# Expert-output row layout in DRAM, routing index preparation, and the final combine-and-normalise tail across the engines

A Trainium2 kernel in raw Bass, reviewed for correctness before it was run.

## The reference

~~~python
import jax, jax.numpy as jnp
from jax import lax
import numpy as np
D_MODEL = 1024
BATCH = 1
SEQ = 1024
DEPTH = 1
DEC_BATCH = 1
DEC_SEQ = 32
PAST_LEN = 128
CHUNK = 64
D_POOL = 512
N_POOL_GROUPS = 4
POOL_GROUP = D_POOL // N_POOL_GROUPS
POOL_WINDOWS = (2, 4, 8, 16)
POOL_HIST = max(POOL_WINDOWS) - 1
D_CONV = 512
CONV_WIDTH = 31
CONV_HIST = CONV_WIDTH - 1
N_EXPERT_GROUPS = 4
EXPERTS_PER_GROUP = 8
TOP_K_INNER = 2
D_EXPERT = 256
IN_COLS = D_POOL + 2 * D_CONV + 2 * D_MODEL
RMS_EPS = 1e-6
LN_EPS = 1e-5
kernel_name = "gated_pool_conformer_hiermoe_stream"
def rmsnorm(x, g):
    xf = x.astype(jnp.float32)
    y = xf * lax.rsqrt(jnp.mean(xf * xf, axis=-1, keepdims=True) + RMS_EPS)
    return (y * g.astype(jnp.float32)).astype(x.dtype)
def pool_mixer(u, hist, past, w_grp, scale):
    B, L, _ = u.shape
    seq = jnp.concatenate([hist.astype(u.dtype), u], axis=1).astype(jnp.float32)
    cs = jnp.pad(jnp.cumsum(seq, axis=1), ((0, 0), (1, 0), (0, 0)))
    t = jnp.arange(L, dtype=jnp.float32)
    means = []
    for gi, w in enumerate(POOL_WINDOWS):
        c0, c1 = gi * POOL_GROUP, (gi + 1) * POOL_GROUP
        end = cs[:, POOL_HIST + 1:POOL_HIST + 1 + L, c0:c1]
        start = cs[:, POOL_HIST + 1 - w:POOL_HIST + 1 - w + L, c0:c1]
        cnt = jnp.minimum(jnp.float32(w), past + t + 1.0)
        means.append((end - start) / cnt[None, :, None])
    mean = jnp.stack(means, axis=2)
    diff = mean - u.astype(jnp.float32).reshape(B, L, N_POOL_GROUPS, POOL_GROUP)
    y = jnp.einsum('blgc,gcd->blgd', diff.astype(u.dtype), w_grp).reshape(B, L, D_POOL)
    return y * scale
def conv_module(v, hist, w_dw, b_dw, ln_g, ln_b):
    seq = jnp.concatenate([hist.astype(v.dtype), v], axis=1)
    y = lax.conv_general_dilated(seq, w_dw[:, None, :], window_strides=(1,), padding='VALID',
                                 dimension_numbers=('NWC', 'WIO', 'NWC'),
                                 feature_group_count=D_CONV)
    yf = (y + b_dw).astype(jnp.float32)
    mu = jnp.mean(yf, axis=-1, keepdims=True)
    var = jnp.mean(jnp.square(yf - mu), axis=-1, keepdims=True)
    yn = (yf - mu) * lax.rsqrt(var + LN_EPS) * ln_g.astype(jnp.float32) + ln_b.astype(jnp.float32)
    return jax.nn.silu(yn).astype(v.dtype)
def hier_moe(h, w_rg, b_rg, w_re, b_re, w_gate, w_up, w_down):
    B, L, _ = h.shape
    hf = h.reshape(B * L, D_MODEL)
    lg = (hf @ w_rg).astype(jnp.float32) + b_rg.astype(jnp.float32)
    pg = jax.nn.softmax(lg, axis=-1)
    g_top = jnp.argmax(lg, axis=-1)
    p_sel = jnp.take_along_axis(pg, g_top[:, None], axis=-1)[:, 0]
    le = ((hf @ w_re).astype(jnp.float32) + b_re.astype(jnp.float32)).reshape(-1, N_EXPERT_GROUPS, EXPERTS_PER_GROUP)
    le_sel = jnp.take_along_axis(le, g_top[:, None, None], axis=1)[:, 0]
    top_v, top_i = lax.top_k(le_sel, TOP_K_INNER)
    w2 = jax.nn.softmax(top_v, axis=-1) * p_sel[:, None]
    combine = jnp.sum(jax.nn.one_hot(top_i, EXPERTS_PER_GROUP, dtype=jnp.float32) * w2[..., None], axis=1)
    y = jnp.zeros((B * L, D_MODEL), jnp.float32)
    for g in range(N_EXPERT_GROUPS):
        cg = combine * (g_top == g).astype(jnp.float32)[:, None]
        a = jnp.einsum('td,edf->tef', hf, w_gate[g])
        b = jnp.einsum('td,edf->tef', hf, w_up[g])
        act = (jax.nn.silu(a) * b) * cg[..., None]
        y = y + jnp.einsum('tef,efd->td', act, w_down[g]).astype(jnp.float32)
    return y.astype(h.dtype).reshape(B, L, D_MODEL)
def layer(x, pool_hist, conv_hist, past, p):
    h = rmsnorm(x, p['g_mix'])
    z = h @ p['w_in']
    o = 0
    u_pool = z[..., o:o + D_POOL]; o += D_POOL
    ga = z[..., o:o + D_CONV]; o += D_CONV
    gb = z[..., o:o + D_CONV]; o += D_CONV
    gate_pool = z[..., o:o + D_MODEL]; o += D_MODEL
    gate_conv = z[..., o:o + D_MODEL]
    v = ga * jax.nn.sigmoid(gb)
    y_pool = pool_mixer(u_pool, pool_hist, past, p['w_pool_grp'], p['pool_scale']) @ p['w_pool_out']
    y_conv = conv_module(v, conv_hist, p['w_dw'], p['b_dw'], p['ln_g'], p['ln_b']) @ p['w_conv_out']
    merged = jax.nn.sigmoid(gate_pool) * y_pool + jax.nn.sigmoid(gate_conv) * y_conv
    x = x + merged @ p['w_out']
    x = x + hier_moe(rmsnorm(x, p['g_ffn']), p['w_rg'], p['b_rg'], p['w_re'], p['b_re'],
                     p['w_gate'], p['w_up'], p['w_down'])
    new_pool = jnp.concatenate([pool_hist.astype(u_pool.dtype), u_pool], axis=1)[:, -POOL_HIST:]
    new_conv = jnp.concatenate([conv_hist.astype(v.dtype), v], axis=1)[:, -CONV_HIST:]
    return x, new_pool, new_conv
def setup_inputs(seed: int = 0) -> dict:
    key = jax.random.key(seed)
    ks = jax.random.split(key, 24)
    n = lambda k, s, sc: jax.random.normal(k, s, jnp.float32) * sc
    G, E, F = N_EXPERT_GROUPS, EXPERTS_PER_GROUP, D_EXPERT
    return {
        'x_prompt': n(ks[0], (BATCH, SEQ, D_MODEL), 1.0),
        'x_sample': n(ks[1], (DEC_BATCH, DEC_SEQ, D_MODEL), 1.0),
        'state_pool': n(ks[2], (DEPTH, DEC_BATCH, POOL_HIST, D_POOL), 1.0),
        'state_conv': n(ks[3], (DEPTH, DEC_BATCH, CONV_HIST, D_CONV), 0.5),
        'g_mix': 1.0 + n(ks[4], (DEPTH, D_MODEL), 0.05),
        'w_in': n(ks[5], (DEPTH, D_MODEL, IN_COLS), D_MODEL ** -0.5),
        'w_pool_grp': n(ks[6], (DEPTH, N_POOL_GROUPS, POOL_GROUP, POOL_GROUP), POOL_GROUP ** -0.5),
        'pool_scale': 1.0 + n(ks[7], (DEPTH, D_POOL), 0.1),
        'w_pool_out': n(ks[8], (DEPTH, D_POOL, D_MODEL), D_POOL ** -0.5),
        'w_dw': n(ks[9], (DEPTH, CONV_WIDTH, D_CONV), CONV_WIDTH ** -0.5),
        'b_dw': n(ks[10], (DEPTH, D_CONV), 0.02),
        'ln_g': 1.0 + n(ks[11], (DEPTH, D_CONV), 0.05),
        'ln_b': n(ks[12], (DEPTH, D_CONV), 0.02),
        'w_conv_out': n(ks[13], (DEPTH, D_CONV, D_MODEL), D_CONV ** -0.5),
        'w_out': n(ks[14], (DEPTH, D_MODEL, D_MODEL), D_MODEL ** -0.5),
        'g_ffn': 1.0 + n(ks[15], (DEPTH, D_MODEL), 0.05),
        'w_rg': n(ks[16], (DEPTH, D_MODEL, G), D_MODEL ** -0.5),
        'b_rg': n(ks[17], (DEPTH, G), 0.01),
        'w_re': n(ks[18], (DEPTH, D_MODEL, G * E), D_MODEL ** -0.5),
        'b_re': n(ks[19], (DEPTH, G * E), 0.01),
        'w_gate': n(ks[20], (DEPTH, G, E, D_MODEL, F), D_MODEL ** -0.5),
        'w_up': n(ks[21], (DEPTH, G, E, D_MODEL, F), D_MODEL ** -0.5),
        'w_down': n(ks[22], (DEPTH, G, E, F, D_MODEL), F ** -0.5),
        'g_final': 1.0 + n(ks[23], (D_MODEL,), 0.05),
    }
def reference(x_prompt, x_sample, state_pool, state_conv, g_mix, w_in, w_pool_grp, pool_scale, w_pool_out,
              w_dw, b_dw, ln_g, ln_b, w_conv_out, w_out, g_ffn, w_rg, b_rg, w_re, b_re, w_gate, w_up, w_down,
              g_final):
    xp, xs = x_prompt, x_sample
    Bp = x_prompt.shape[0]
    npp, ncp, nps, ncs = [], [], [], []
    for l in range(DEPTH):
        p = {'g_mix': g_mix[l], 'w_in': w_in[l], 'w_pool_grp': w_pool_grp[l], 'pool_scale': pool_scale[l],
             'w_pool_out': w_pool_out[l], 'w_dw': w_dw[l], 'b_dw': b_dw[l], 'ln_g': ln_g[l], 'ln_b': ln_b[l],
             'w_conv_out': w_conv_out[l], 'w_out': w_out[l], 'g_ffn': g_ffn[l], 'w_rg': w_rg[l], 'b_rg': b_rg[l],
             'w_re': w_re[l], 'b_re': b_re[l], 'w_gate': w_gate[l], 'w_up': w_up[l], 'w_down': w_down[l]}
        zp = jnp.zeros((Bp, POOL_HIST, D_POOL), xp.dtype)
        zc = jnp.zeros((Bp, CONV_HIST, D_CONV), xp.dtype)
        xp, pp, cp = layer(xp, zp, zc, 0, p)
        xs, ps, cs = layer(xs, state_pool[l], state_conv[l], PAST_LEN, p)
        npp.append(pp); ncp.append(cp); nps.append(ps); ncs.append(cs)
    y_prompt = rmsnorm(xp, g_final)
    y_sample = rmsnorm(xs, g_final)
    new_pool_prompt = jnp.stack(npp, axis=0)
    new_conv_prompt = jnp.stack(ncp, axis=0)
    new_pool_sample = jnp.stack(nps, axis=0)
    new_conv_sample = jnp.stack(ncs, axis=0)
    return (y_prompt, y_sample, new_pool_prompt, new_conv_prompt, new_pool_sample, new_conv_sample)
_drawn_inputs = setup_inputs
def setup_inputs(seed=0):
    import zlib
    import numpy as np
    out = dict(_drawn_inputs(seed))
    spreads = {}
    factors = {'ln_b': 4.574, 'b_re': 3.455, 'b_rg': 5.94}
    for name, (base, spread) in spreads.items():
        noise = np.random.default_rng([zlib.crc32(name.encode()), seed]).standard_normal(out[name].shape)
        drawn = base * np.exp(spread * noise) if base else spread * noise
        out[name] = __import__('jax').numpy.asarray(drawn.astype(out[name].dtype))
    for name, factor in factors.items():
        out[name] = (out[name] * factor).astype(out[name].dtype)
    return out
~~~

## The kernel before

This version passed the check below.

Parts that the change does not touch are left out, as marked.

~~~python
from contextlib import ExitStack
import concourse.bass as bass
from concourse import mybir
ACT = mybir.ActivationFunctionType
ALU = mybir.AluOpType
AX = mybir.AxisListType
F32 = mybir.dt.float32
F32R = mybir.dt.float32r
BF16 = mybir.dt.bfloat16
U32 = mybir.dt.uint32
I32 = mybir.dt.int32
P = 128
D = 1024
KD = D // P
SEQ = 1024
DEC = 32
LN_W = 272
T = SEQ + DEC
TILES = (T + P - 1) // P
LAST = T - (TILES - 1) * P
XS, XN = 4, 3
CH = T // 3
CHUNKS = 3
D_POOL = 512
D_CONV = 512
GR = D_POOL // P
PH = 15
CW = 31
HIST = CW - 1
UW = PH + SEQ + PH + DEC
VW = HIST + SEQ + HIST + DEC
CWID = SEQ + HIST + DEC
G = 4
E = 8
GE = G * E
F = 256
KF = F // P
NR = G + GE
CAP = 104
PASSES = (T + CAP - 1) // CAP
NOWHERE = 1.0e6
WB = 4
RMS_EPS = 1e-6
LN_EPS = 1e-5
def build(nc, I, O):
    with ExitStack() as ctx:
        def sem(name):
            return ctx.enter_context(nc.semaphore(name))
# ... lines 49 to 61 left out
        HT = KD * T
# ... lines 63 to 72 left out
        U = at("U", [P, GR, UW], F32, r_uv)
        V = at("V", [P, GR, VW], F32, r_uv + GR * UW * 4)
        C = at("C", [P, GR, CWID], F32, r_uv)
# ... lines 76 to 93 left out
        M = at("M", [P, KD, T], F32, r_m)
        x1 = at("x1", [P, TILES, D], F32, r_m)
        S = at("S", [P, 2, T], F32, r_s)
# ... lines 97 to 118 left out
        L = at("L", [P, TILES, NR], F32, r_w + 21792)
# ... lines 120 to 164 left out
        A = const("A", [P, TILES, GE], BF16)
# ... lines 166 to 170 left out
        X = at("X", [P, 4, D], F32, r_h + 49152)
        Y = [at(f"Y{u}", [P, D], F32, o) for u, o in enumerate((r_uv + 24576, r_uv + 28672, r_s + 4352, r_wo))]
        XT = at("XT", [P, 2, KD, P], F32, r_yp + 24576)
# ... lines 174 to 177 left out
        AT = at("AT", [P, KF, P], F32, r_w + 6144)
# ... lines 179 to 194 left out
        H2 = nc.dram_tensor("H2", (T, D), F32, kind="Internal").ap()
        YK = nc.dram_tensor("YK", (2 * T, D), F32, kind="Internal").ap()
        ps = ctx.enter_context(nc.psum_tensor("ps", [P, 8, 512], F32))
# ... lines 198 to 276 left out
        s_yD = sem("s_yD")
        s_gc = sem("s_gc")
        s_f1 = sem("s_f1")
        s_gfin = sem("s_gfin")
        s_fq = sem("s_fq")
        s_fs = sem("s_fs")
        s_fr = sem("s_fr")
        s_fa = sem("s_fa")
        s_fo = sem("s_fo")
        s_tri = sem("s_tri")
        s_ct = sem("s_ct")
        s_wl = [sem(f"s_wl{u}") for u in range(WB)]
        s_xg = [sem(f"s_xg{u}") for u in range(4)]
        s_ys = [sem(f"s_ys{u}") for u in range(WB)]
        s_yy = [sem(f"s_yy{t}") for t in range(TILES)]
        s_fx = sem("s_fx")
        w_in_v = I["w_in"][0].rearrange("(k p) m -> p k m", p=P)
        xp = I["x_prompt"][0]
        block = ctx.enter_context(nc.Block())
        def x_rows(t):
            return (xp[t * P:(t + 1) * P, :], P) if t < TILES - 1 else (I["x_sample"][0], LAST)
        def wait(eng, s, v):
            if not isinstance(v, int) or v > 0:
                eng.wait_ge(s, v)
        def groups(eng, step, p):
            for i in range(2):
                for u in range(WB):
                    step(p, i, u)
            with eng.Fori(2, GE // WB - 1) as i:
                for u in range(WB):
                    step(p, i, u)
            for u in range(WB):
                step(p, GE // WB - 1, u)
        def rounds(eng, one):
# ... lines 311 to 313 left out
            with eng.If(n > 1):
                with eng.Fori(1, n) as p:
                    one(p)
            return n
        def runs(c, hist):
            a, b = c * CH, (c + 1) * CH
# ... lines 320 to 323 left out
            if b > SEQ:
                s = max(a, SEQ)
                out.append((s - a, 2 * hist + s, b - s))
            return out
        def turned(t, q, n):
            bank = (2 * t if t < 3 else 6) + q
            return ps[:, bank, :].rearrange("p (k t) -> p k t", k=4)[:, :, 0:n]
        NU, NV = GR, 2 * GR
        NG = NU + NV
        NB = NG + 1
        NC = NB + 2 * KD
        NP = NC + 2 * KD
        GATE_P = D_POOL + 2 * D_CONV
        GATE_C = GATE_P + D
        A_TAPS = 11
        B_TAPS = (3, 2)
        assert A_TAPS + sum(B_TAPS) * KD // 2 == CW
        w_po_v = I["w_pool_out"][0].rearrange("(k p) m -> p k m", p=P)
        w_co_v = I["w_conv_out"][0].rearrange("(k p) m -> p k m", p=P)
        w_out_v = I["w_out"][0].rearrange("(k p) m -> p k m", p=P)
        LN_PIECES = [(a, min(LN_W, CWID - a)) for a in range(0, CWID, LN_W)]
        BIAS, LN_G, LN_B, SCALE = 0, GR, 2 * GR, 3 * GR
        @block.sync
        def _(sp):
            def first_weights(s):
                sp.dma_start(w_raw[:, s], w_in_v[:, :, s * P:(s + 1) * P]).then_inc(s_w[s], 16)
            for t in range(TILES):
                src, n = x_rows(t)
                if t >= XS:
                    sp.wait_ge(s_xn, t - XS + 1)
                sp.dma_start(xs[0:n, t % XS, :], src).then_inc(s_x[t % XS], 16)
                if t == 0:
                    sp.dma_start(g_mix_b[:], I["g_mix"][0].partition_broadcast(P)).then_inc(s_const, 16)
                if t in (2, 3):
                    first_weights(t - 2)
                if t == XS:
                    for q, v in enumerate(("b_dw", "ln_g", "ln_b", "pool_scale")):
                        sp.dma_start(vec_in[q * GR:(q + 1) * GR, :],
                                     I[v][0].rearrange("(g p) -> g p", p=P)).then_inc(s_hist, 16)
# ... lines 363 to 392 left out
                    j = 2 * i + jj - 1
                    panel(NC - 2 + 2 * j, 1, GATE_C - P + j * P)
                    panel(NC - 1 + 2 * j, 0, j * P - P, w_co_v, GR)
                wo_quarter(0, i)
            wo_quarter(1, 1)
            sp.wait_ge(s_free[0], (NP + 1) // 2)
            sp.dma_start(g_ffn_b[:], I["g_ffn"][0].partition_broadcast(P)).then_inc(s_rc, 16)
            sp.dma_start(w_r[:, :, 0:G], I["w_rg"][0].rearrange("(p c) g -> p c g", p=P)).then_inc(s_rc, 16)
            sp.dma_start(w_r[:, :, G:NR], I["w_re"][0].rearrange("(p c) g -> p c g", p=P)).then_inc(s_rc, 16)
            sp.dma_start(b_r[:, 0:G], I["b_rg"][0].partition_broadcast(P)).then_inc(s_rc, 16)
            sp.dma_start(b_r[:, G:NR], I["b_re"][0].partition_broadcast(P)).then_inc(s_rc, 16)
            def h2_store(t):
                n = P if t < TILES - 1 else LAST
                sp.wait_ge(s_h2, t + 1)
                sp.dma_start(H2[t * P:t * P + n, :], h2[0:n, t % 2, :]).then_inc(s_h2st[t % 2], 16)
            def store(t):
                n = P if t < TILES - 1 else LAST
                dst = O["y_prompt"][0, t * P:(t + 1) * P, :] if t < TILES - 1 else O["y_sample"][0]
                sp.wait_ge(s_fo, t + 1)
                sp.dma_start(dst, x1[0:n, t, :]).then_inc(s_out, 16)
            gate_v = I["w_gate"][0].rearrange("g e (p c) f -> (g e) p c f", p=P)
            up_v = I["w_up"][0].rearrange("g e (p c) f -> (g e) p c f", p=P)
            down_v = I["w_down"][0].rearrange("g e (c p) d -> (g e) p c d", p=P)
            def load(e, it, u, part=None):
                parts = ((gate_v, wgu[u][:, 0], s_gu), (up_v, wgu[u][:, 1], s_gu), (down_v, wdn[u][:], s_down))
                for src, dst, s_used in parts if part is None else parts[part:part + 1]:
                    if part is None:
                        wait(sp, s_used, it - WB + 1)
                    s1 = src[e] if isinstance(e, int) else src[bass.ds(e, 1)].rearrange("a p k f -> (a p) k f")
                    sp.dma_start(dst, s1).then_inc(s_wl[u], 16)
            for n in range(2 * TILES):
                h, t = divmod(n, TILES)
                src, rows = x_rows(t)
                if n >= 2:
                    sp.wait_ge(s_res, n - 1)
                sp.dma_start(xr[0:rows, n % 2, :], src[:, h * 512:(h + 1) * 512]).then_inc(s_xr[n % 2], 16)
                if 1 <= n < 4:
                    wo_quarter(1, n + 1)
                if h == 1 and t >= 2:
                    h2_store(t - 2)
                    if t % 2 == 0:
# ... lines 434 to 444 left out
            for part in (1, 2):
                load(WB - 1, 0, WB - 1, part)
            sp.dma_start(g_fin_b[:], I["g_final"].partition_broadcast(P)).then_inc(s_gfin, 16)
            with sp.Fori(1, GE // WB) as i:
                for u in range(WB):
                    load(i * WB + u, i * WB + u, u)
            sp.wait_ge(s_np, 1)
            n_pass = sp.value_load(np_i[0:1, 0:1], min_val=1, max_val=PASSES)
            with sp.If(n_pass > 1):
                with sp.Fori(1, n_pass) as p:
                    with sp.Fori(0, GE // WB) as i:
                        for u in range(WB):
                            load(i * WB + u, p * GE + i * WB + u, u)
            for u in range(WB):
                sp.wait_ge(s_ys[u], n_pass * (16 * (GE // WB)))
            for t in range(TILES):
                n = P if t < TILES - 1 else LAST
                sp.dma_start(yy[0:n, t], YK.rearrange("(k t) d -> t k d", k=2)[t * P:t * P + n]).then_inc(s_yy[t], 16)
            for t in range(TILES):
                store(t)
            sp.wait_ge(s_out, 16 * TILES)
            sp.wait_ge(s_tail, 64)
        @block.gpsimd
        def _(pool):
            pool.memset(ident[:], 0.0).then_inc(s_zero, 1)
            pool.wait_ge(s_zero, 1)
            pool.affine_select(out=ident[:], in_=ident[:], compare_op=ALU.not_equal, fill=1.0,
                               base=0, pattern=[[-1, P]], channel_multiplier=1).then_inc(s_ident, 1)
            pool.memset(eps_rms[:], RMS_EPS).then_inc(s_eps, 1)
            pool.memset(U[:, :, 0:PH], 0.0)
            pool.memset(V[:, :, 0:HIST], 0.0).then_inc(s_ident, 1)
            pool.memset(eps_ln[:], LN_EPS)
            pool.memset(ln_mean[:], 1.0 / D_CONV).then_inc(s_ident, 1)
            for c in range(16):
                pool.memset(inv_cnt[:, c:c + 1], 1.0 / (c + 1))
# ... lines 480 to 488 left out
            for g in range(GR):
                w = 2 << g
                src = U[:, g, :]
                for k in range(g + 1):
                    lag, lo = 1 << k, (2 << k) - 1
                    link(pool.tensor_tensor(win[:, k % 2, lo:UW], src[:, lo:UW], src[:, lo - lag:UW - lag], ALU.add))
                    src = win[:, k % 2, :]
                link(pool.tensor_tensor(diff[:, 0:w - 1], src[:, PH:PH + w - 1], inv_cnt[:, 0:w - 1], ALU.mult))
                pool.tensor_scalar(diff[:, w - 1:SEQ], src[:, PH + w - 1:PH + SEQ], 1.0 / w, None, ALU.mult)
                link(pool.tensor_scalar(diff[:, SEQ:T], src[:, UW - DEC:UW], 1.0 / w, None, ALU.mult))
                pool.tensor_tensor(diff[:, 0:SEQ], diff[:, 0:SEQ], U[:, g, PH:PH + SEQ], ALU.subtract)
                link(pool.tensor_tensor(diff[:, SEQ:T], diff[:, SEQ:T], U[:, g, UW - DEC:UW], ALU.subtract))
# ... lines 501 to 522 left out
            link(pool.tensor_copy(row_f[:], row_i[:]))
            pool.tensor_scalar(thr[:], io[:, 0:PASSES - 1], float(CAP), float(CAP), ALU.mult, ALU.add)
            link(pool.tensor_copy(row_hi[:], row_f[:]))
            link(pool.tensor_tensor(row_lo[:], row_f[:], row_hi[:], ALU.subtract))
            link(pool.tensor_scalar(valid[:], row_f[:, TILES - 1, 0:1], float(T + 1), None, ALU.is_lt))
            pool.wait_ge(s_o, 2 * TILES)
            link(pool.tensor_copy(slot_f[:], slot_i[:]))
# ... lines 530 to 542 left out
            def scatter(p, i, u):
# ... lines 544 to 546 left out
                pool.reg_add(s_bound, pool.zero_reg, 2 * T - 1)
                pool.indirect_dma_start(out=YK, out_offset=bass.IndirectOffsetOnAxis(ap=s_now[0:CAP, u:u + 1], axis=0),
                                        in_=Y[u][0:CAP, :], in_offset=None,
                                        bounds_check=s_bound, oob_is_err=False).then_inc(s_ys[u], 16)
            def ahead(p, i, u):
                gather(p, i + 1, u)
                scatter(p, i, u)
            def one(p):
                for u in range(WB):
                    gather(p, 0, u)
                for u in range(WB):
                    ahead(p, 0, u)
                with pool.Fori(1, GE // WB - 1) as i:
                    for u in range(WB):
                        ahead(p, i, u)
                for u in range(WB):
                    scatter(p, GE // WB - 1, u)
            rounds(pool, one)
            pool.wait_ge(s_gfin, 16)
            for t in range(TILES):
                n = P if t < TILES - 1 else LAST
                pool.wait_ge(s_fx, t + 1)
                pool.tensor_tensor(x1[0:n, t, :], x1[0:n, t, :], g_fin_b[0:n, :], ALU.mult).then_inc(s_fo, 1)
        @block.scalar
        def _(act):
            def h_hi_copy(t):
                n = P if t < TILES - 1 else LAST
                act.wait_ge(s_xT, t + 1)
                for q in range(2):
                    a = act.activation(h_hi[:, 4 * q:4 * q + 4, t * P:t * P + n], turned(t, q, n), ACT.Copy)
                a.then_inc(s_hhi, 1)
            def split_hi(n, s, K=KD):
                act.wait_ge(s_w[s], 8 * (n - s) + 16)
                act.activation(w_hi[:, s, 0:K], w_raw[:, s, 0:K], ACT.Copy).then_inc(s_whi, 1)
            act.wait_ge(s_eps, 1)
            act.activation(first_root[:], eps_rms[:], ACT.Sqrt)
            for t in range(TILES):
                n = P if t < TILES - 1 else LAST
                act.wait_ge(s_x[t % XS], 16 * (t // XS + 1))
                if t >= 1:
                    act.wait_ge(s_sq, t)
                act.activation(squares[0:n, :], xs[0:n, t % XS, :], ACT.Square,
                               accum_out=sumsq[0:n, t:t + 1]).then_inc(s_sq, 1)
                act.wait_ge(s_sq, t + 1)
                act.activation(rstd[0:n, t:t + 1], sumsq[0:n, t:t + 1], ACT.Sqrt, scale=1.0 / D, bias=eps_rms[0:n, :]).then_inc(s_std, 1)
                if t >= 1:
                    h_hi_copy(t - 1)
# ... lines 594 to 596 left out
            def pool_input(n, c):
                for (a, pos, w) in runs(c, PH):
                    op = act.activation(U[:, n, pos:pos + w], ps[:, 3 * (n % 2) + c, a:a + w], ACT.Copy)
                return op
            for c in range(CHUNKS):
                for n in range(2):
# ... lines 603 to 657 left out
            def ln_square(p):
                a, w = LN_PIECES[p]
                act.wait_ge(s_cen, p + 1)
                wait(act, s_var, p)
                act.activation(ln_sq[:, :, 0:w], C[:, :, a:a + w], ACT.Square).then_inc(s_csq, 1)
            def ln_root(p):
                w = LN_PIECES[p][1]
                act.wait_ge(s_var, p + 1)
                wait(act, s_norm, p)
                act.activation(ln_rstd[:, 0:w], ps[:, 7, 0:w], ACT.Sqrt, bias=eps_ln[:]).then_inc(s_lstd, 1)
            def swish(p):
                act.wait_ge(s_norm, p + 1)
# ... lines 670 to 684 left out
            def pair(i):
# ... lines 686 to 693 left out
                act.wait_ge(s_wo, 16 * i + 16)
                act.activation(wo_hi[0][:, bass.ds(2 * i, 2), :], wo_raw[:], ACT.Copy).then_inc(s_wohi, 1)
            with act.Fori(0, KD // 2 - 1) as i:
                pair(i)
            pair(KD // 2 - 1)
            act.wait_ge(s_mm, 3 * (NP - 1))
            for k in range(KD):
                act.wait_ge(s_free[0], (NP - 1) // 2 - KD + k + 2)
                act.activation(h_hi[:, k, :], M[:, k, :], ACT.Copy).then_inc(s_mhi, 1)
            with act.Fori(0, 4) as q:
                act.wait_ge(s_wo, 16 * q + 80)
                act.activation(wo_hi[1][:, bass.ds(2 * q, 2), :], wo_raw[:], ACT.Copy).then_inc(s_wohi, 1)
            def h2_turned(t):
                n = P if t < TILES - 1 else LAST
                act.wait_ge(s_h2T, t + 1)
                wait(act, s_lg, t - 1)
                for q in range(2):
                    src = ps[:, 4 + q, :].rearrange("p (k t) -> p k t", k=4)[:, :, 0:n]
                    a = act.activation(h2T[:, t % 2, 4 * q:4 * q + 4, 0:n], src, ACT.Copy)
                a.then_inc(s_h2c, 1)
            for t in range(TILES):
                n = P if t < TILES - 1 else LAST
                act.wait_ge(s_res, TILES + t + 1)
                wait(act, s_sq2, t)
                act.activation(squares2[0:n, :], x1[0:n, t, :], ACT.Square, accum_out=sumsq[0:n, t:t + 1]).then_inc(s_sq2, 1)
                act.wait_ge(s_sq2, t + 1)
                act.activation(rstd[0:n, t:t + 1], sumsq[0:n, t:t + 1], ACT.Sqrt, scale=1.0 / D,
                               bias=eps_rms[0:n, :]).then_inc(s_std2, 1)
                if t >= 1:
                    h2_turned(t - 1)
# ... lines 724 to 728 left out
            def x_turned(it, b):
                act.wait_ge(s_tx, it + 1)
                wait(act, s_gu, it - 1)
                act.activation(XT[:, b, 0:4, 0:CAP], ps[:, 0, :].rearrange("p (c t) -> p c t", c=4)[:, :, 0:CAP], ACT.Copy).then_inc(s_xtA, 1)
            def y_out(it, u, uses):
                act.wait_ge(s_down, it + 1)
                wait(act, s_ys[u], 16 * uses)
                act.activation(Y[u][0:CAP, 0:512], ps[0:CAP, 4 + 2 * (u % 2), :], ACT.Copy).then_inc(s_yA, 1)
            def step(p, i, u):
                it = p * GE + i * WB + u
                b = u % 2
                act.wait_ge(s_gu, it + 1)
                wait(act, s_act, it - 1)
                act.activation(sg[:, b, :, 0:CAP], ps[:, 2 + b, 0:KF * CAP].rearrange("p (c t) -> p c t", c=KF), ACT.Silu).then_inc(s_sg, 1)
                if not (isinstance(i, int) and i == GE // WB - 1 and u == WB - 1):
                    x_turned(it + 1, 1 - b)
                if not (isinstance(i, int) and i == 0 and u == 0):
                    y_out(it - 1, (u - 1) % WB, p * (GE // WB) + i + (u - 1) // WB)
                act.wait_ge(s_wl[u], 48 * (p * (GE // WB) + i + 1))
                wait(act, s_down, it)
                for c in range(KF):
                    op = act.activation(wdn_hi[c][:], wdn[u][:, c, :], ACT.Copy)
                op.then_inc(s_dnhi, 1)
            def one(p):
                x_turned(p * GE, 0)
                groups(act, step, p)
                y_out(p * GE + GE - 1, WB - 1, (p + 1) * (GE // WB) - 1)
            rounds(act, one)
            def scaled(t):
                n = P if t < TILES - 1 else LAST
                act.wait_ge(s_fr, t + 1)
                act.activation(x1[0:n, t, :], x1[0:n, t, :], ACT.Copy, scale=rstd[0:n, t:t + 1]).then_inc(s_fx, 1)
            for t in range(TILES):
                n = P if t < TILES - 1 else LAST
                act.wait_ge(s_fa, t + 1)
                wait(act, s_fq, t - 1)
                act.activation(sq3[0:n, t % 2, :], x1[0:n, t, :], ACT.Square, accum_out=sumsq[0:n, t:t + 1]).then_inc(s_fq, 1)
                act.wait_ge(s_fq, t + 1)
                act.activation(rstd[0:n, t:t + 1], sumsq[0:n, t:t + 1], ACT.Sqrt, scale=1.0 / D,
                               bias=eps_rms[0:n, :]).then_inc(s_fs, 1)
                if t >= 1:
                    scaled(t - 1)
            scaled(TILES - 1)
        @block.vector
        def _(dve):
            def h_lo_split(t):
                n = P if t < TILES - 1 else LAST
                dve.wait_ge(s_hhi, t + 1)
                for q in range(2):
                    d = dve.tensor_tensor(h_lo[:, 4 * q:4 * q + 4, t * P:t * P + n], turned(t, q, n),
                                          h_hi[:, 4 * q:4 * q + 4, t * P:t * P + n].bitcast(F32), ALU.subtract)
                d.then_inc(s_hlo, 1)
            def split_lo(n, s, K=KD):
                dve.wait_ge(s_whi, n + 1)
                dve.tensor_tensor(w_lo[:, s, 0:K], w_raw[:, s, 0:K], w_hi[:, s, 0:K].bitcast(F32),
                                  ALU.subtract).then_inc(s_wlo, 1)
            dve.wait_ge(s_const, 16)
            for t in range(TILES):
                n = P if t < TILES - 1 else LAST
                dve.wait_ge(s_std, t + 1)
                dve.reciprocal(rstd[0:n, t:t + 1], rstd[0:n, t:t + 1]).then_inc(s_rstd, 1)
                dve.wait_ge(s_rstd, t + 1)
                if t >= XN:
                    dve.wait_ge(s_xT, t - XN + 1)
                dve.scalar_tensor_tensor(out=xn[0:n, t % XN, :], in0=xs[0:n, t % XS, :], scalar=rstd[0:n, t:t + 1],
                                         in1=g_mix_b[0:n, :], op0=ALU.mult, op1=ALU.mult).then_inc(s_xn, 1)
                if t >= 1:
                    h_lo_split(t - 1)
# ... lines 797 to 858 left out
            def taps(k0, k, base):
                for g in range(GR):
                    dve.wait_ge(s_conv, base + g + 1)
                    dve.scalar_tensor_tensor(out=C[:, g, :], in0=V[:, g, bass.ds(k0 + k, CWID)],
                                             scalar=w_dw[:, g, bass.ds(k0 + k, 1)], in1=C[:, g, :],
                                             op0=ALU.mult, op1=ALU.add).then_inc(s_conv, 1)
            def later_taps(i, jj):
                k0 = A_TAPS + sum(B_TAPS) * i
# ... lines 867 to 896 left out
            def ln_scale(p):
# ... lines 898 to 900 left out
                dve.wait_ge(s_lrec, p + 1)
                dve.tensor_tensor(C[:, :, a:a + w], C[:, :, a:a + w], wide(ln_rstd[:, 0:w], w), ALU.mult).then_inc(s_norm, 1)
            def swish_split(p):
                a, w = LN_PIECES[p]
# ... lines 905 to 928 left out
            def pair(i):
                for jj in range(2):
# ... lines 931 to 940 left out
                    for c in range(CHUNKS):
                        dve.wait_ge(s_mm, 3 * (n + 1) + c + 1)
                        sc = S[:, jj:jj + 1, c * CH:(c + 1) * CH]
                        dve.tensor_tensor(sc, sc, ps[:, c:c + 1, 0:CH], ALU.mult).then_inc(s_sy, 1)
                    for c in range(CHUNKS):
                        sc = S[:, jj:jj + 1, c * CH:(c + 1) * CH]
# ... lines 947 to 958 left out
            def h2_tile(t):
                n = P if t < TILES - 1 else LAST
                dve.wait_ge(s_std2, t + 1)
                dve.reciprocal(rstd[0:n, t:t + 1], rstd[0:n, t:t + 1]).then_inc(s_rs2, 1)
                dve.wait_ge(s_rs2, t + 1)
                if t == 0:
                    dve.wait_ge(s_rc, 16 * 5)
                wait(dve, s_h2T, t - 1)
                wait(dve, s_h2st[t % 2], 16 * (t // 2))
                dve.scalar_tensor_tensor(out=h2[0:n, t % 2, :].rearrange("r (c p) -> r p c", c=KD),
                                         in0=x1[0:n, t, :].rearrange("r (p c) -> r p c", c=KD), scalar=rstd[0:n, t:t + 1],
                                         in1=g_ffn_b[0:n, :].rearrange("r (p c) -> r p c", c=KD),
                                         op0=ALU.mult, op1=ALU.mult).then_inc(s_h2, 1)
            for n in range(2 * TILES):
                h, t = divmod(n, TILES)
# ... lines 974 to 976 left out
                dve.tensor_tensor(x1[0:rows, t, h * 512:(h + 1) * 512], xr[0:rows, n % 2, :], ps[0:rows, (n + 3) % 4, :],
                                  ALU.add).then_inc(s_res, 1)
                if n < 4:
                    wo_lo_quarter(1, n)
# ... lines 981 to 1019 left out
            link(dve.tensor_tensor(A[:], flat[0], flat[1], ALU.add))
            dve.tensor_scalar(A[:, TILES - 1, :], A[:, TILES - 1, :], valid[:], None, ALU.mult).then_inc(s_cum, 1)
            for k in range(2):
                link(dve.tensor_scalar(flat[k][:, TILES - 1, :], flat[k][:, TILES - 1, :], valid[:], None, ALU.mult))
# ... lines 1024 to 1047 left out
            link(dve.tensor_tensor(ge8[:], nmax[:].to_broadcast((P, PASSES - 1)), thr[:], ALU.is_gt))
            link(dve.tensor_reduce(np_f[:], ge8[:], AX.X, ALU.add))
            dve.tensor_scalar(np_i[:], np_f[:], 1.0, None, ALU.add).then_inc(s_np, 1)
            def x_turned(it, b):
                dve.wait_ge(s_tx, it + 1)
                wait(dve, s_gu, it - 1)
                dve.tensor_copy(XT[:, b, 4:8, 0:CAP], ps[:, 1, :].rearrange("p (c t) -> p c t", c=4)[:, :, 0:CAP]).then_inc(s_xtD, 1)
            def column(ap, e):
                return ap[0:CAP, e:e + 1] if isinstance(e, int) else ap[0:CAP, bass.ds(e, 1)]
            def g_column(e, u):
                dve.tensor_copy(g_now[0:CAP, u:u + 1], column(g_idx, e)).then_inc(s_gc, 1)
            def y_out(it, u, uses, e):
                dve.wait_ge(s_down, it + 1)
                wait(dve, s_ys[u], 16 * uses)
                dve.tensor_copy(s_now[0:CAP, u:u + 1], column(s_idx, e))
                dve.tensor_copy(Y[u][0:CAP, 512:1024], ps[0:CAP, 5 + 2 * (u % 2), :]).then_inc(s_yD, 1)
            def step(p, i, u):
                it = p * GE + i * WB + u
                b = u % 2
                if not (isinstance(i, int) and i == GE // WB - 1):
                    g_column(i * WB + u + WB, u)
                dve.wait_ge(s_sg, it + 1)
                wait(dve, s_down, it - 1)
                wait(dve, s_act, it)
                dve.tensor_tensor(AT[:, :, 0:CAP], sg[:, b, :, 0:CAP],
                                  ps[:, 2 + b, KF * CAP:2 * KF * CAP].rearrange("p (c t) -> p c t", c=KF),
                                  ALU.mult).then_inc(s_prod, 1)
                dve.wait_ge(s_prod, it + 1)
                dve.tensor_copy(AT_hi[:, b, :, 0:CAP], AT[:, :, 0:CAP]).then_inc(s_athi, 1)
                dve.wait_ge(s_athi, it + 1)
                dve.tensor_tensor(AT_lo[:, b, :, 0:CAP], AT[:, :, 0:CAP], AT_hi[:, b, :, 0:CAP].bitcast(F32),
                                  ALU.subtract).then_inc(s_act, 1)
                if not (isinstance(i, int) and i == GE // WB - 1 and u == WB - 1):
                    x_turned(it + 1, 1 - b)
                if not (isinstance(i, int) and i == 0 and u == 0):
                    y_out(it - 1, (u - 1) % WB, p * (GE // WB) + i + (u - 1) // WB, i * WB + u - 1)
                dve.wait_ge(s_dnhi, it + 1)
                for c in range(KF):
                    op = dve.tensor_tensor(wdn_lo[u][:, c, :], wdn[u][:, c, :], wdn_hi[c][:].bitcast(F32), ALU.subtract)
                op.then_inc(s_dnlo, 1)
            PREP = 6
            def one(p):
                step_no = [0]
                def prep(op):
                    step_no[0] += 1
                    op.then_inc(s_prep, 1)
                    dve.wait_ge(s_prep, p * PREP + step_no[0])
                if not isinstance(p, int):
                    for k in range(2):
                        placed(k).then_inc(s_where, 1)
                dve.wait_ge(s_rows, p + 1)
                prep(dve.tensor_reduce(found[0:CAP], ps[0:CAP, 6, 0:2 * GE].rearrange("p (h e) -> p e h", h=2), AX.X, ALU.add))
                prep(dve.tensor_scalar(wrap[0:CAP], found[0:CAP], 0.0, NOWHERE, ALU.is_equal, ALU.mult))
                prep(dve.scalar_tensor_tensor(out=s_idx[0:CAP], in0=found[0:CAP], scalar=-1.0, in1=wrap[0:CAP], op0=ALU.add, op1=ALU.add))
                prep(dve.tensor_scalar(wrap[0:CAP], s_idx[0:CAP], float(T), -float(T), ALU.is_ge, ALU.mult))
                prep(dve.tensor_tensor(g_idx[0:CAP], s_idx[0:CAP], wrap[0:CAP], ALU.add))
                prep(dve.tensor_scalar(rank[:], rank[:], -float(CAP), None, ALU.add))
                for u in range(WB):
                    g_column(u, u)
                x_turned(p * GE, 0)
                groups(dve, step, p)
                y_out(p * GE + GE - 1, WB - 1, (p + 1) * (GE // WB) - 1, GE - 1)
            rounds(dve, one)
            def root(t):
                n = P if t < TILES - 1 else LAST
                dve.wait_ge(s_fs, t + 1)
                dve.reciprocal(rstd[0:n, t:t + 1], rstd[0:n, t:t + 1]).then_inc(s_fr, 1)
            for t in range(TILES):
                n = P if t < TILES - 1 else LAST
                dve.wait_ge(s_yy[t], 16)
                for k in range(2):
                    wait(dve, s_f1, t + k)
                    dve.scalar_tensor_tensor(out=x1[0:n, t, :], in0=yy[0:n, t, k, :], scalar=wts[0:n, t, k:k + 1],
                                             in1=x1[0:n, t, :], op0=ALU.mult, op1=ALU.add).then_inc((s_f1, s_fa)[k], 1)
                    if k == 0 and t >= 1:
                        root(t - 1)
            root(TILES - 1)
        @block.tensor
        def _(pe):
            def product(bank, w, s, hi, lo, K, c):
                for k in range(K):
                    for q, (a, r) in enumerate(((w_hi, hi), (w_hi, lo), (w_lo, hi))):
                        m = pe.matmul(ps[:, bank, 0:CH], a[:, s, w + k, :], r[:, w + k, c * CH:(c + 1) * CH],
                                      start=(k == 0 and q == 0), stop=(k == K - 1 and q == 2))
                return m
            def turn(t):
                n = P if t < TILES - 1 else LAST
                pe.wait_ge(s_xn, t + 1)
                if t >= 4:
                    pe.wait_ge(s_hlo, t)
                for k in range(KD):
                    m = pe.transpose(turned(t, k // 4, n)[:, k % 4, :], xn[0:n, t % XN, k * P:(k + 1) * P], ident[0:n, 0:n])
                m.then_inc(s_xT, 1)
# ... lines 1141 to 1204 left out
            with pe.Fori(0, KD - 1) as j:
                panel(NB + 2 * j, NG // 2 + j, 1, h_hi, h_lo, KD)
                panel(NB + 1 + 2 * j, NG // 2 + 1 + j, 0, y_hi, y_lo, GR)
            def ln_sum(src, bank, p, s_done):
                w = LN_PIECES[p][1]
                for g in range(GR):
                    m = pe.matmul(ps[:, bank, 0:w], ln_mean[:], src(g), start=(g == 0), stop=(g == GR - 1))
                m.then_inc(s_done, 1)
            def mean(p):
                a, w = LN_PIECES[p]
                wait(pe, s_cen, p)
                ln_sum(lambda g: C[:, g, a:a + w], 6, p, s_mean)
            def variance(p):
                w = LN_PIECES[p][1]
                pe.wait_ge(s_csq, p + 1)
                wait(pe, s_lstd, p)
                ln_sum(lambda g: ln_sq[:, g, 0:w], 7, p, s_var)
            n = NC - 2
# ... lines 1223 to 1249 left out
            def h2_turn(t):
                n = P if t < TILES - 1 else LAST
                pe.wait_ge(s_h2, t + 1)
                wait(pe, s_h2c, t)
                for c in range(KD):
                    m = pe.transpose(ps[:, 4 + c // 4, (c % 4) * P:(c % 4) * P + n], h2[0:n, t % 2, c * P:(c + 1) * P],
# ... lines 1256 to 1300 left out
            def x_turn(it, u, quarter):
                pe.wait_ge(s_xg[u], 16 * (quarter + 1))
                wait(pe, s_xtA, it)
                wait(pe, s_xtD, it)
                for c in range(KD):
                    r = P if c == 0 else CAP
                    m = pe.transpose(ps[:, c // 4, (c % 4) * P:(c % 4) * P + r], X[0:r, u, c * P:(c + 1) * P], ident[0:r, 0:r])
                m.then_inc(s_tx, 1)
            def down(it, u):
                b = u % 2
                pe.wait_ge(s_act, it + 1)
                wait(pe, s_yA, it - 1)
                wait(pe, s_yD, it - 1)
                pe.wait_ge(s_dnlo, it + 1)
                for h in range(2):
# ... lines 1316 to 1322 left out
            def step(p, i, u):
# ... lines 1324 to 1326 left out
                pe.wait_ge(s_xtD, it + 1)
                wait(pe, s_act, it - 1)
                pe.wait_ge(s_wl[u], 48 * (p * (GE // WB) + i + 1))
                for h in range(2):
# ... lines 1331 to 1340 left out
            def one(p):
                wait(pe, s_yA, p * GE)
                for k in range(2):
                    pe.wait_ge(s_where, 2 * p + k + 1)
# ... lines 1345 to 1352 left out
_INS = ['x_prompt', 'x_sample', 'state_pool', 'state_conv', 'g_mix', 'w_in', 'w_pool_grp', 'pool_scale',
        'w_pool_out', 'w_dw', 'b_dw', 'ln_g', 'ln_b', 'w_conv_out', 'w_out', 'g_ffn', 'w_rg', 'b_rg', 'w_re',
        'b_re', 'w_gate', 'w_up', 'w_down', 'g_final']
_OUTS = [('y_prompt', (1, SEQ, D)), ('y_sample', (1, DEC, D)), ('new_pool_prompt', (1, 1, PH, D_POOL)),
         ('new_conv_prompt', (1, 1, HIST, D_CONV)), ('new_pool_sample', (1, 1, PH, D_POOL)),
         ('new_conv_sample', (1, 1, HIST, D_CONV))]
def kernel(**inputs):
# ... lines 1360 to 1364 left out
    for name in _INS:
        a = _np.ascontiguousarray(inputs[name])
        arrays[f"in_{name}"] = a
        ins[name] = nc.dram_tensor(f"in_{name}", a.shape, mybir.dt.from_np(a.dtype), kind="ExternalInput").ap()
    for name, shape in _OUTS:
        outs[name] = nc.dram_tensor(f"out_{name}", shape, F32, kind="ExternalOutput").ap()
# ... lines 1371 to 1374 left out
~~~

## The change

The change stores each token's two expert outputs next to each other in `YK`, so that the final load of a token tile reads one contiguous run per partition. To do so it derives the scatter row as twice the token plus the choice, from the token index and a 0/1 flag. It also handles the short sample tile first in the tail. The last scale and gain become one VectorE instruction in place of a ScalarE step and a GpSimd step, and ScalarE's Sqrt table is brought in ahead of the tail.

~~~diff
--- before.py
+++ after.py
@@ -288,9 +288,8 @@
         s_wl = [sem(f"s_wl{u}") for u in range(WB)]
         s_xg = [sem(f"s_xg{u}") for u in range(4)]
         s_ys = [sem(f"s_ys{u}") for u in range(WB)]
         s_yy = [sem(f"s_yy{t}") for t in range(TILES)]
-        s_fx = sem("s_fx")
         w_in_v = I["w_in"][0].rearrange("(k p) m -> p k m", p=P)
         xp = I["x_prompt"][0]
         block = ctx.enter_context(nc.Block())
         def x_rows(t):
@@ -340,8 +339,9 @@
         assert A_TAPS + sum(B_TAPS) * KD // 2 == CW
         w_po_v = I["w_pool_out"][0].rearrange("(k p) m -> p k m", p=P)
         w_co_v = I["w_conv_out"][0].rearrange("(k p) m -> p k m", p=P)
         w_out_v = I["w_out"][0].rearrange("(k p) m -> p k m", p=P)
+        TAIL = [TILES - 1] + list(range(TILES - 1))
         LN_PIECES = [(a, min(LN_W, CWID - a)) for a in range(0, CWID, LN_W)]
         BIAS, LN_G, LN_B, SCALE = 0, GR, 2 * GR, 3 * GR
         @block.sync
         def _(sp):
@@ -404,12 +404,12 @@
             def h2_store(t):
                 n = P if t < TILES - 1 else LAST
                 sp.wait_ge(s_h2, t + 1)
                 sp.dma_start(H2[t * P:t * P + n, :], h2[0:n, t % 2, :]).then_inc(s_h2st[t % 2], 16)
-            def store(t):
+            def store(i, t):
                 n = P if t < TILES - 1 else LAST
                 dst = O["y_prompt"][0, t * P:(t + 1) * P, :] if t < TILES - 1 else O["y_sample"][0]
-                sp.wait_ge(s_fo, t + 1)
+                sp.wait_ge(s_fo, i + 1)
                 sp.dma_start(dst, x1[0:n, t, :]).then_inc(s_out, 16)
             gate_v = I["w_gate"][0].rearrange("g e (p c) f -> (g e) p c f", p=P)
             up_v = I["w_up"][0].rearrange("g e (p c) f -> (g e) p c f", p=P)
             down_v = I["w_down"][0].rearrange("g e (c p) d -> (g e) p c d", p=P)
@@ -456,13 +456,13 @@
                         for u in range(WB):
                             load(i * WB + u, p * GE + i * WB + u, u)
             for u in range(WB):
                 sp.wait_ge(s_ys[u], n_pass * (16 * (GE // WB)))
-            for t in range(TILES):
+            for t in TAIL:
                 n = P if t < TILES - 1 else LAST
-                sp.dma_start(yy[0:n, t], YK.rearrange("(k t) d -> t k d", k=2)[t * P:t * P + n]).then_inc(s_yy[t], 16)
-            for t in range(TILES):
-                store(t)
+                sp.dma_start(yy[0:n, t], YK.rearrange("(t k) d -> t k d", k=2)[t * P:t * P + n]).then_inc(s_yy[t], 16)
+            for i, t in enumerate(TAIL):
+                store(i, t)
             sp.wait_ge(s_out, 16 * TILES)
             sp.wait_ge(s_tail, 64)
         @block.gpsimd
         def _(pool):
@@ -561,13 +561,8 @@
                         ahead(p, i, u)
                 for u in range(WB):
                     scatter(p, GE // WB - 1, u)
             rounds(pool, one)
-            pool.wait_ge(s_gfin, 16)
-            for t in range(TILES):
-                n = P if t < TILES - 1 else LAST
-                pool.wait_ge(s_fx, t + 1)
-                pool.tensor_tensor(x1[0:n, t, :], x1[0:n, t, :], g_fin_b[0:n, :], ALU.mult).then_inc(s_fo, 1)
         @block.scalar
         def _(act):
             def h_hi_copy(t):
                 n = P if t < TILES - 1 else LAST
@@ -753,23 +748,17 @@
                 x_turned(p * GE, 0)
                 groups(act, step, p)
                 y_out(p * GE + GE - 1, WB - 1, (p + 1) * (GE // WB) - 1)
             rounds(act, one)
-            def scaled(t):
+            act.activation(den[:, 0:1], eps_rms[:], ACT.Sqrt)
+            for i, t in enumerate(TAIL):
                 n = P if t < TILES - 1 else LAST
-                act.wait_ge(s_fr, t + 1)
-                act.activation(x1[0:n, t, :], x1[0:n, t, :], ACT.Copy, scale=rstd[0:n, t:t + 1]).then_inc(s_fx, 1)
-            for t in range(TILES):
-                n = P if t < TILES - 1 else LAST
-                act.wait_ge(s_fa, t + 1)
-                wait(act, s_fq, t - 1)
-                act.activation(sq3[0:n, t % 2, :], x1[0:n, t, :], ACT.Square, accum_out=sumsq[0:n, t:t + 1]).then_inc(s_fq, 1)
-                act.wait_ge(s_fq, t + 1)
+                act.wait_ge(s_fa, i + 1)
+                wait(act, s_fq, i - 1)
+                act.activation(sq3[0:n, i % 2, :], x1[0:n, t, :], ACT.Square, accum_out=sumsq[0:n, t:t + 1]).then_inc(s_fq, 1)
+                act.wait_ge(s_fq, i + 1)
                 act.activation(rstd[0:n, t:t + 1], sumsq[0:n, t:t + 1], ACT.Sqrt, scale=1.0 / D,
                                bias=eps_rms[0:n, :]).then_inc(s_fs, 1)
-                if t >= 1:
-                    scaled(t - 1)
-            scaled(TILES - 1)
         @block.vector
         def _(dve):
             def h_lo_split(t):
                 n = P if t < TILES - 1 else LAST
@@ -1084,9 +1073,9 @@
                 dve.wait_ge(s_dnhi, it + 1)
                 for c in range(KF):
                     op = dve.tensor_tensor(wdn_lo[u][:, c, :], wdn[u][:, c, :], wdn_hi[c][:].bitcast(F32), ALU.subtract)
                 op.then_inc(s_dnlo, 1)
-            PREP = 6
+            PREP = 7
             def one(p):
                 step_no = [0]
                 def prep(op):
                     step_no[0] += 1
@@ -1098,31 +1087,46 @@
                 dve.wait_ge(s_rows, p + 1)
                 prep(dve.tensor_reduce(found[0:CAP], ps[0:CAP, 6, 0:2 * GE].rearrange("p (h e) -> p e h", h=2), AX.X, ALU.add))
                 prep(dve.tensor_scalar(wrap[0:CAP], found[0:CAP], 0.0, NOWHERE, ALU.is_equal, ALU.mult))
                 prep(dve.scalar_tensor_tensor(out=s_idx[0:CAP], in0=found[0:CAP], scalar=-1.0, in1=wrap[0:CAP], op0=ALU.add, op1=ALU.add))
-                prep(dve.tensor_scalar(wrap[0:CAP], s_idx[0:CAP], float(T), -float(T), ALU.is_ge, ALU.mult))
-                prep(dve.tensor_tensor(g_idx[0:CAP], s_idx[0:CAP], wrap[0:CAP], ALU.add))
+                prep(dve.tensor_scalar(wrap[0:CAP], s_idx[0:CAP], float(T), 1.0, ALU.is_ge, ALU.mult))
+                prep(dve.scalar_tensor_tensor(out=g_idx[0:CAP], in0=wrap[0:CAP], scalar=-float(T), in1=s_idx[0:CAP], op0=ALU.mult, op1=ALU.add))
                 prep(dve.tensor_scalar(rank[:], rank[:], -float(CAP), None, ALU.add))
                 for u in range(WB):
                     g_column(u, u)
+                prep(dve.scalar_tensor_tensor(out=s_idx[0:CAP], in0=g_idx[0:CAP], scalar=2.0, in1=wrap[0:CAP], op0=ALU.mult, op1=ALU.add))
                 x_turned(p * GE, 0)
                 groups(dve, step, p)
                 y_out(p * GE + GE - 1, WB - 1, (p + 1) * (GE // WB) - 1, GE - 1)
             rounds(dve, one)
-            def root(t):
-                n = P if t < TILES - 1 else LAST
-                dve.wait_ge(s_fs, t + 1)
+            def rows_of(i):
+                return P if TAIL[i] < TILES - 1 else LAST
+            def add_expert(i, k, s_done):
+                t, n = TAIL[i], rows_of(i)
+                dve.scalar_tensor_tensor(out=x1[0:n, t, :], in0=yy[0:n, t, k, :], scalar=wts[0:n, t, k:k + 1],
+                                         in1=x1[0:n, t, :], op0=ALU.mult, op1=ALU.add).then_inc(s_done, 1)
+            def root(i):
+                t, n = TAIL[i], rows_of(i)
+                dve.wait_ge(s_fs, i + 1)
                 dve.reciprocal(rstd[0:n, t:t + 1], rstd[0:n, t:t + 1]).then_inc(s_fr, 1)
-            for t in range(TILES):
-                n = P if t < TILES - 1 else LAST
+            def finished(i):
+                t, n = TAIL[i], rows_of(i)
+                dve.wait_ge(s_fr, i + 1)
+                dve.scalar_tensor_tensor(out=x1[0:n, t, :], in0=x1[0:n, t, :], scalar=rstd[0:n, t:t + 1],
+                                         in1=g_fin_b[0:n, :], op0=ALU.mult, op1=ALU.mult).then_inc(s_fo, 1)
+            dve.wait_ge(s_gfin, 16)
+            for i, t in enumerate(TAIL):
                 dve.wait_ge(s_yy[t], 16)
-                for k in range(2):
-                    wait(dve, s_f1, t + k)
-                    dve.scalar_tensor_tensor(out=x1[0:n, t, :], in0=yy[0:n, t, k, :], scalar=wts[0:n, t, k:k + 1],
-                                             in1=x1[0:n, t, :], op0=ALU.mult, op1=ALU.add).then_inc((s_f1, s_fa)[k], 1)
-                    if k == 0 and t >= 1:
-                        root(t - 1)
+                add_expert(i, 0, s_f1)
+                if i >= 2:
+                    finished(i - 2)
+                dve.wait_ge(s_f1, i + 1)
+                add_expert(i, 1, s_fa)
+                if i >= 1:
+                    root(i - 1)
+            finished(TILES - 2)
             root(TILES - 1)
+            finished(TILES - 1)
         @block.tensor
         def _(pe):
             def product(bank, w, s, hi, lo, K, c):
                 for k in range(K):
~~~

## The check

The check is the build for the chip, then a run in the instruction-level simulator with its race detector on. The run must end, and the outputs must be finite and agree with the reference within bounds. The ways it can end:

A. it passes
B. a data race: two accesses to the same memory (SBUF, PSUM or DRAM) that nothing orders, a PSUM bank conflict among them
C. a semaphore race: a wait that different increments can meet, or an increment or clear that is not ordered with a wait and can change what the wait sees
D. deadlock or hang: instructions wait on each other for ever, whether the build finds the cycle, the simulator stops, or the run times out
E. NaN or inf turns up in an output or on the way
F. wrong values: finite, but they differ from the reference by more than the check allows
G. a read of memory that was never written or still holds another tile's data, or an access out of bounds
H. the build refuses the kernel: no space, an operand or instruction that the hardware rules do not allow, or a check of the builder such as low-precision accumulation
I. the chip stops the program with an error

## The review, before the run

**Scatter indices.** `row_f[:, TILES - 1, 0:1]` is compared with `T + 1`, so `found` is token + 1 for choice 0. With the old `-float(T)` wrap and the old `(k t)` view, choice 1 adds T.
- After step 3, `s_idx` is k·1056 + t for a real slot and 999999 for an empty one.
- Step 4 makes `wrap` equal to k, or 1 for an empty slot.
- Step 5 gives `g_idx` = t, or 998943 when empty. Both match the old values, so the gather is unchanged.
- Step 7 gives 2t + k, at most 2111, which equals `2 * T - 1`. An empty slot becomes 1997887, exact in fp32 (below 2^24) and above the bound, so it is still dropped.
- In elements, 1997887·1024 is about 2.046e9, below 2^31. The byte offset exceeds 32 bits, but the bound is given as a row index.

**YK readback.** `"(t k) d -> t k d"` puts row 2t + k at [t, k], matching the scatter. Every valid token has both choices, so all 2112 rows are written. SP still waits `n_pass * (16 * (GE // WB))` on each `s_ys[u]`, which is 128 per pass for eight scatters, before any `yy` load.

**Prep counts.** There are now seven `prep` calls and `PREP = 7`, so pass p waits 7p + 1 to 7p + 7. Step 7 overwrites `s_idx` after step 5 has read it and been waited for. It is itself waited for before any `y_out` reads a column. `wrap` is not rewritten between steps 4 and 7. The previous pass's `y_out` reads come earlier on the same engine, and the wait after the new pass's first `prep` step covers them. The `g_column` copies between steps 6 and 7 only read `g_idx`, and their `s_gc` count is unchanged.

**Tail order.** `TAIL` is [8, 0, …, 7]. `s_yy[t]` stays one semaphore per tile; the other tail semaphores count positions i.
- `finished(i - 2)` covers 0 to 6 in the loop, then 7 and 8 follow.
- `root(i - 1)` covers 0 to 7, then 8. Each `finished(i)` comes after `root(i)` in VectorE program order.
- `root(i - 1)` waits `s_fs >= i`, for which ScalarE needs `s_fa >= i`, already reached. There is no cycle.
- `s_fo` gets nine increments, all from VectorE and in position order. `store(i, t)` waits i + 1 for that same tile.

**x1 and rstd.** The second add waits `s_f1 >= i + 1`, so it sees the first. ScalarE's Square waits `s_fa`. `root` waits `s_fs`, after both the Square's read of `x1` and the Sqrt's write of `rstd`. `finished` waits `s_fr`, so its scalar operand is not read stale: the Trainium skill's Vector engine page warns that program order alone does not protect such a read. The in-place `x1` write uses identical input and output patterns. Tile 8 uses 32 rows on every operand.

**sq3.** Slot i % 2 is reused two positions later, behind `wait(act, s_fq, i - 1)`.

**g_fin_b.** VectorE now waits `s_gfin` at 16 before its first use. The GpSimd reader is gone, and so is `s_fx` with all its visible uses.

**Numerics.** The product x1·rstd·g keeps its factors and order, in fp32. No PSUM bank changes owner.

**Least trusted place.** `act.activation(den[:, 0:1], eps_rms[:], ACT.Sqrt)` has no wait of its own. Earlier VectorE uses of `den` in routing would be ordered before it, because ScalarE has waited on many later VectorE increments such as `s_act`. Its declaration is not visible. If it shared bytes with `yy` or with a `Y` buffer still being scattered, this write would race. If its rank were not two, the shapes could clash. The slice fits a small [P, TILES] routing constant whose life ended long before, and the write is a throwaway that nothing reads afterwards.

Chances: A 0.89, B 0.04, C 0.01, D 0.01, E 0.005, F 0.02, G 0.01, H 0.01, I 0.005.

Forecast: A.

## The result

The version passed the check. It also gave the right result on a Trainium2 chip.

## Which parts matter

Each of these was run through the same check:

- the change without its part at lines 1107 to 1125 (from `x_turned(p * GE, 0)`) of the kernel before: deadlocked ("DeadlockException: Deadlock detected! / simulate(): machine quiescent with 5 timeline(s) still parked — deadlock: /   core 0 I-575: parked on SemWait { wait: SyncWait { sync_type: semaphore, id: 194, ant_name: Some("s_fo"), wait_mode: sem_ge_imm, wait_value: Some(1), wait_reg: None }, receive_overhead_ns: 0 }")

## Why

The riskiest part is the handover of the tail from three compute engines to two. `store(i, t)` on SP waits `sp.wait_ge(s_fo, i + 1)`. The GpSimd loop that used to raise `s_fo` is gone, so `finished(i)` on VectorE is now its only producer among the lines shown. `finished` runs for positions 0 to 6 inside the loop, then 7, then 8, which makes nine increments against waits of 1 to 9.

One run decides this point. With the part at lines 1107 to 1125 left out, the simulator stopped with SP's wait on `s_fo` for the value 1 still parked. That wait stands in the first `store`, after the `s_ys` waits and the `yy` loads. No instruction shown would then raise `s_fo`, so it is a wait without a producer rather than a cycle. The message does not say what the other four timelines waited for.

**Counts by position.** `TAIL` begins with tile 8, so counts have to follow the position i, not the tile t. VectorE reaches `root(0)` in trip i = 1, when `s_fa` stands at 2. ScalarE's first tail wait needs only `s_fa >= 1`, so it delivers the `s_fs` that `root(0)` wants. Had ScalarE kept `t + 1`, its first wait would be for 9, while VectorE sat at `root(0)` unable to add more: a deadlock (not run).

**x1 and rstd.** The second add waits `dve.wait_ge(s_f1, i + 1)`. The in-place write in `finished` comes after `root(i)`, whose wait on `s_fs` puts it behind ScalarE's Square and Sqrt. `dve.wait_ge(s_fr, i + 1)` guards the scalar operand. At the end, `root(TILES - 1)` and `finished(TILES - 1)` are neighbours, and the Vector engine page of the Trainium skill reports that a per-partition statistic just written by a reduction was read stale as the next instruction's scalar operand when no semaphore stood between them.

**Row layout.** `wrap` is now the flag k, `g_idx` is t, and step 7 makes `s_idx` = 2t + k, at most 2111, which is the scatter's bound. An empty slot goes 999999, 998943, 1997887: exact in fp32 and still above the bound. The load reads through `"(t k) d -> t k d"`, so row 2t + k lands in `yy` as choice k of token t. Keeping `"(k t) d -> t k d"` would have paired tokens with other tokens' outputs, finite but wrong (not run).

**Prep counts.** Seven calls per pass match `PREP = 7`. With 6 left in place, pass 1 would wait for 7 after its first step, a value pass 0 had already reached, so the second step could read `found` too early (not run). Pass 0 multiplies `PREP` by zero and cannot show the slip.

**den and g_fin_b.** The write to `den[:, 0:1]` has no wait of its own. The build took it and the race detector stayed silent, which settles the concern for this run, although the declaration of `den` is not visible. `dve.wait_ge(s_gfin, 16)` precedes every use of `g_fin_b` shown on VectorE.

The evidence does not settle whether `n_pass` exceeded 1, so the count across passes rests on arithmetic. Nothing shown tests the index change by itself, nor whether the new layout or tail order is faster.

## On a chip

This version also gave the right result on a Trainium2 chip, so the pass was borne out there for the run that was made. What stays open is the number of passes in that run and any gain in speed, since nothing shown reports either. In the tail, VectorE's reads of what VectorE itself wrote are covered in the code by the waits on `s_f1`, `s_fs` and `s_fr`.

## The review in hindsight

The forecast was right. A central step was counting the tail semaphores other than `s_yy[t]` by position: "`s_fo` gets nine increments, all from VectorE and in position order." The run with the VectorE part left out confirms that SP depends on VectorE for `s_fo`, because SP then parks at the first `s_fo` wait; it does not test the counts by position. Working the index through for a real slot and for an empty one covered the wrong-value case for the scatter rows.

The place it trusted least, the write to `den`, proved harmless in the runs made. Its remark about a small routing constant was a guess, because the declaration is left out; the review did say that the declaration is not visible.

One gap is minor. The review derived the waits 7p + 1 to 7p + 7 without saying that pass 0 would pass with any value of `PREP`, so only a second pass can test that constant.

## What to carry to other kernels

When a tail stage moves from one engine to another, list each semaphore's producers again and check that every wait still has one: here, leaving out the new producer left the store waiting for ever. When the processing order changes, check on every engine whether counts follow the position or the tile. When a row numbering changes, work the writer's index and the reader's view through together, including the largest row and the out-of-range marker. The Trainium skill's Vector engine page gives the reason to keep a semaphore between a computed per-partition scalar and its use on the same engine.
